# A change to a kernel

A Trainium2 kernel in raw Bass. Each change is traced through the code before it is run; then its result is given, and at the end why.

## The inputs

From the reference program:

~~~python
D_MODEL = 1024
BATCH = 1
SEQ = 256
DEPTH = 1
D_PLE = 256
M_HEADS = 4
M_QK = 128
M_V = 256
M_WIDTH = M_HEADS * M_V
M_CHUNK = 64
CONV_W = 4
A_HEADS = 8
A_DH = 64
A_WIDTH = A_HEADS * A_DH
IDX_HEADS = 8
IDX_DH = 64
TOPK_MAX = 256
Q_BLOCK = 128
REL_BUCKETS = 32
REL_MAX_DIST = 128
D_MIX = M_WIDTH + A_WIDTH
EPS = 1e-6
PROJ_SIZES = [
    M_HEADS * M_QK,
    M_HEADS * M_QK,
    M_WIDTH,
    M_WIDTH,
    M_WIDTH,
    2 * M_HEADS,
    A_WIDTH,
    A_WIDTH,
    A_WIDTH,
    A_WIDTH,
    IDX_HEADS * IDX_DH,
    IDX_DH,
    IDX_HEADS,
]
PROJ_TOTAL = int(sum(PROJ_SIZES))
SPLIT_POINTS = [int(v) for v in np.cumsum(PROJ_SIZES)[:-1]]
DEPTH_2 = 2
N_MIXERS = 4
GATHER_CHUNK = 16
MAX_POS_OFFSET = 4096
MLA_HEADS = 8
MLA_NOPE = 128
MLA_ROPE = 64
MLA_V = 128
MLA_Q_RANK = 256
MLA_KV_RANK = 256
ROPE_BASE = 10000.0
MOBA_HEADS = 8
MOBA_HD = 128
MOBA_BLOCK = 256
MOBA_TOPK = 3
NSA_HEADS = 8
NSA_GROUPS = 2
NSA_HD = 128
NSA_CMP_LEN = 32
NSA_CMP_STRIDE = 16
def setup_inputs(seed=0):
    out = dict(first_inputs(seed))
    for name, value in second_inputs(seed + 1).items():
        if name != "x":
            out[name + "_2"] = value
    return out
def setup_inputs(seed=0):
    import zlib
    import numpy as np
    out = dict(_drawn_inputs(seed))
    spreads = {}
    factors = {'ffn_conv_b_2': 8.0, 'mla_q_norm_2': 8.0, 'mla_kv_norm_2': 8.0}
    for name, (base, spread) in spreads.items():
        noise = np.random.default_rng([zlib.crc32(name.encode()), seed]).standard_normal(out[name].shape)
        drawn = base * np.exp(spread * noise) if base else spread * noise
        out[name] = __import__('jax').numpy.asarray(drawn.astype(out[name].dtype))
    for name, factor in factors.items():
        out[name] = (out[name] * factor).astype(out[name].dtype)
    return out
~~~

## The kernel

This version passes the check below. Parts that the changes do not touch are left out, as marked.

~~~python
import numpy as np
import concourse.bass as bass
from concourse import mybir
from contextlib import ExitStack
BIG = 1e30
COLS = [("norm_in", 8), ("conv_w", 32), ("fconv_w", 132), ("fconv_b", 44), ("q_norm", 2), ("kv_norm", 2),
        ("mod_b", 96), ("c", 8), ("b_gate", 2), ("inv_freq", 1), ("sign", 1), ("nf", 8), ("ln", 64)]
CONSTS = [("ident", 128), ("ones", 256), ("cm", 256), ("cmT", 256)]
def spans(table):
    out, at = {}, 0
    for name, n in table:
        out[name] = (at, at + n)
        at += n
    return out, at
COL_AT, NCOL = spans(COLS)
CONST_AT, NCONST = spans(CONSTS)
LAG = 1
DELAY = 2
P0, P1, P2, P3, P4, P5 = 0, .5, .25, 0, 0, .0
SHARE = 0.5
D1 = 1.05
# ... lines 22 to 27 stand in the diff
        self.sem, self.count, self.items, self.seen = sem, 0, [], {}
    def wait(self, tokens):
        for t in tokens:
            if t is None:
                continue
            if isinstance(t, list):
                self.wait(t)
                continue
            sem, value = t
            if self.seen.get(sem.name, 0) < value:
                self.seen[sem.name] = value
                self.items.append((None, (sem, value), None, None, 0))
    def op(self, tokens, fn, *args, **kw):
        self.wait(tokens)
        self.count += 1
        self.items.append((fn, args, kw, self.sem, 1))
        return self.sem, self.count
    def quiet(self, tokens, fn, *args, **kw):
        self.wait(tokens)
        self.items.append((fn, args, kw, None, 0))
    def dma(self, tokens, sem, value, fn, *args, **kw):
        self.wait(tokens)
        self.items.append((fn, args, kw, sem, 16))
        return sem, value
    def emit(self, eng):
        for fn, args, kw, sem, by in self.items:
            if fn is None:
                eng.wait_ge(*args)
            elif sem is None:
                fn(*args, **kw)
            else:
                fn(*args, **kw).then_inc(sem, by)
# ... lines 60 to 62 left out
        self.ap, self.free = ap, []
# ... lines 64 to 76 left out
        s.free = tokens
        self.spots.insert(0, s)
        return s
    def get(self):
        s = min((x for x in self.spots if x.free is not None), key=lambda x: x.since)
        s.last, s.free = s.free, None
        return s
def build(nc, D, out):
    f32, f32r, i32 = mybir.dt.float32, mybir.dt.float32r, mybir.dt.int32
    ALU, ACT, AX = mybir.AluOpType, mybir.ActivationFunctionType, mybir.AxisListType
    MUL, ADD, SUB, MAX, MIN = ALU.mult, ALU.add, ALU.subtract, ALU.max, ALU.min
    ctx = ExitStack()
    with ctx:
        def sb(name, cols, dt=f32):
            return ctx.enter_context(nc.sbuf_tensor(name, [128, cols], dt))
        def sem(name):
            return ctx.enter_context(nc.semaphore(name))
        P, V, A, G, S = (Queue(sem(n)) for n in ("s_pe", "s_dve", "s_act", "s_pool", "s_sp"))
        ve, ac, po, pe = nc.vector, nc.scalar, nc.gpsimd, nc.tensor
# ... lines 96 to 98 left out
        for i, r_ in enumerate(raw.spots):
            r_.sem, r_.count = sem(f"s_w{i}"), 0
        def more_raw(ap, tokens):
            r_ = raw.add(ap, tokens)
            r_.sem, r_.count = sem(f"s_w{len(raw.spots) - 1}"), 0
        wsp = sb("wsp", NW * 2048, f32r)
        parts_ = Turn([wsp[:, i * 2048:(i + 1) * 2048] for i in range(NW)])
        def load(src, n=1024):
            s = raw.get()
            s.count += 16
            return s, S.dma(s.last, s.sem, s.count, nc.sync.dma_start, s.ap[:, 0:n], src)
        def rows(name, off, n):
            return load(bass.AP(D[name].tensor, off, [[0, 128], [1, n]]), n)
        class Stream:
# ... lines 113 to 115 left out
            def fetch(self):
                name, u, n = self.plan[len(self.ready) + len(self.loads)]
                self.loads.append(load(D[name][u][:, 0:n], n))
            def prepare(self):
# ... lines 120 to 126 left out
                self.ready.append([name, u, w, hi, lo, [th, tr], r, n])
            def low(self):
                name, u, w, hi, lo, toks, r, n = self.ready[self.lows]
                self.turn += self.pool
                if self.turn >= 1:
                    self.turn -= 1
                    tl = G.op(toks, po.tensor_tensor, lo, r.ap[:, 0:n], hi.bitcast(f32), SUB)
# ... lines 134 to 162 left out
            def beside(self, gen, rate):
                t = [gen, rate, 0.0]
                self.tasks.append(t)
                return t
# ... lines 167 to 171 left out
        psum = Turn([ctx.enter_context(nc.psum_tensor(f"ps{i}", [128, 512], f32))[:, :] for i in range(8)])
        cst = sb("cst", NCONST)
        cols = sb("cols", NCOL)
        X = sb("X", 2048)[:, :].rearrange("p (t n) -> p t n", t=2)
# ... lines 176 to 186 left out
        gscr = nc.dram_tensor("gscr", [8, 128, 383], f32, kind="Internal").ap()
# ... lines 188 to 205 left out
        class Parts:
# ... lines 207 to 212 left out
            def part(self, a, b):
# ... lines 214 to 216 left out
        s_in = [sem(f"s_in{i}") for i in range(7)]
        s_rb = sem("s_rb")
        xsrc = D["x"].rearrange("(t p) n -> t p n", t=2)
        t_x = [S.dma([], s_in[2], 16, nc.sync.dma_start, X[:, 0, :], xsrc[0])]
        t_cst = S.dma([], s_in[0], 16, nc.sync.dma_start, cst[:, 0:384], D["consts"][:, 0:384])
        t_x.append(S.dma([], s_in[5], 16, nc.sync.dma_start, X[:, 1, :], xsrc[1]))
        t_cols = S.dma([], s_in[1], 16, nc.sync.dma_start, cols[:, :], D["cols"])
        relb = tiny(8)
# ... lines 225 to 228 left out
        def plan(name, n, cols_=1024):
            units.extend((name, u, cols_) for u in range(n))
# ... lines 231 to 240 left out
        units.extend(("w_out", u, 1024) for u in range(6, 12))
# ... lines 242 to 245 left out
        for g in range(2):
            units.extend([("mla_uk", g, 1024), ("mla_uq", 2 * g, 1024), ("mla_uq", 2 * g + 1, 1024)])
        plan("mla_o", 8)
        for i in range(2):
            if i == 1:
                plan("moba_v", 8)
                for h in range(0, 8, 2):
                    for n_ in ("q", "k"):
                        units.extend((f"moba_{n_}", h + e, 1024) for e in range(2))
                plan("moba_o", 8)
            for u in range(11):
                for n_ in ("a", "b"):
                    units.extend((f"ffn_{n_}{i}", 2 * u + e, 1024) for e in range(2))
                if u:
                    units.extend((f"ffn_o{i}", 2 * u - 2 + e, 1024) for e in range(2))
            units.extend((f"ffn_o{i}", 20 + e, 1024) for e in range(2))
        W = Stream(units)
        for _ in range(3):
            W.fetch()
        t_cst2 = S.dma([], s_in[6], 16, nc.sync.dma_start, cst[:, 384:NCONST], D["consts"][:, 384:NCONST])
        def mm(tokens, o, l, r, start, stop, mark=False, group=True):
            if mark:
                return P.op(tokens, pe.matmul, o, l, r, start=start, stop=stop)
            P.quiet(tokens, pe.matmul, o, l, r, start=start, stop=stop)
        def mm3(tokens, o, l, r, start, stop, mark=False):
            (lh, ll), (rh, rl) = l, r
            mm(tokens, o, lh, rh, start, False)
            mm([], o, lh, rl, False, False)
            return mm([], o, ll, rh, False, stop, mark)
        def proj_b(x, nk, name, first, blocks, evac, outer=False):
            per = 8 // nk
            if outer:
                got = [W.next(name, first + j) for j in range(2)]
                b = psum.get()
# ... lines 280 to 289 left out
            for j in range(2 if outer else 0, blocks):
                if j % per == 0:
                    w, hi, lo, tw = W.next(name, first + j // per)
                if j % 2 == 0:
                    b = psum.get()
# ... lines 295 to 303 left out
        def proj_a(x, nk, name, first, blocks, evac, tail=False, before=None):
            nq = nk // 2
            for cb in range(blocks):
                bs = [psum.get(), psum.get()]
# ... lines 308 to 329 left out
        def split(f, hi, lo, tokens, pool=False):
            t1 = A.op(tokens, ac.copy, hi, f)
            if pool:
                t2 = G.op([t1], po.tensor_tensor, lo, f, hi.bitcast(f32), SUB)
# ... lines 334 to 336 left out
        def transposed(src, deps, dst, nk, scale=None, shift=None, need=None, order=None, apart=False):
# ... lines 338 to 340 left out
            def low_part():
                k, s, t1 = pending.pop(0)
                if k == 4:
                    t2 = G.op([t1], po.tensor_tensor, dst.lo2[k // 2], s.ap, dst.hi2[k // 2].bitcast(f32), SUB)
# ... lines 345 to 349 left out
            if apart:
                for k in range(0, nk, 2):
                    banks[k] = psum.get()
                    for i in range(2):
                        P.quiet([dep(0, k), banks[k].last, t_cst], pe.transpose,
                                banks[k].ap[:, i * 256:i * 256 + 128], src(0, k + i), ID)
            for k in order or range(0, nk, 2):
                b = banks[k] if apart else psum.get()
                for i in range(2):
                    for t in range(1 if apart else 0, 2):
                        o = b.ap[:, i * 256 + t * 128:i * 256 + (t + 1) * 128]
                        if i == 1 and t == 1:
                            last = P.op([dep(t, k), b.last, t_cst], pe.transpose, o, src(t, k + i), ID)
                        else:
                            P.quiet([dep(t, k), b.last, t_cst], pe.transpose, o, src(t, k + i), ID)
                if scale is None:
# ... lines 366 to 368 left out
                elif shift is None:
                    t1 = [A.op([last, need], ac.activation, dst.hi[k + i], b.ap[:, i * 256:(i + 1) * 256],
                               ACT.Copy, scale=scale(k + i)) for i in range(2)]
                    for i in range(2):
                        t2 = V.op([t1, need], ve.scalar_tensor_tensor, dst.lo[k + i], b.ap[:, i * 256:(i + 1) * 256],
                                  scale(k + i), dst.hi[k + i].bitcast(f32), MUL, SUB)
                        dst.dep[k + i] = [t1, t2]
                    b.free = [t2]
                else:
                    s = wk.get()
                    for i in range(2):
                        o, f = s.ap[:, i * 256:(i + 1) * 256], b.ap[:, i * 256:(i + 1) * 256]
                        if k == 6:
                            t1 = A.op([last, s.last, need], ac.activation, o, f, ACT.Identity, bias=shift(k + i),
                                      scale=scale(k + i))
                        else:
                            t1 = V.op([last, s.last, need], ve.tensor_scalar, o, f, scale(k + i), shift(k + i),
# ... lines 386 to 388 left out
                    pending.append((k, s, t1))
# ... lines 390 to 397 left out
        def rsqrt(src, o, n, scale, eps, tokens):
            t = V.op(tokens, ve.tensor_scalar, o, src, scale, eps, MUL, ADD)
            return G.op([t, t_hn], po.tensor_tensor, o, o, half_neg[:, 0:n], ALU.pow)
# ... lines 401 to 404 left out
                return V.op(tokens, ve.tensor_copy, o, i)
            return A.op(tokens, ac.copy, o, i)
        XT = Parts(XTr, 0, 8)
        qkT = grid(take(2048), 8)
        GTf = take(2048)
        GT = grid(GTf, 2)
        aqk = grid(take(2048), 8)
        azT = grid(take(1024), 4)
        iqT = grid(take(1024), 4)
        ikT = take(256)
        mv = take(2 * 4 * 258).rearrange("p (t h n) -> p t h n", t=2, h=4)
        avf = take(1024)
        av = grid(avf, 2)
        scr = take(2816)
        MX = Parts(ra, 0, 12)
        TB = grid(ra[:, 6144:8192], 8)
        sel, onehot = azT[0:4, 0:2, :].rearrange("p k n -> p (k n)"), av[0:32, 0, 0:384]
        ss = tiny(2)
# ... lines 423 to 433 stand in the diff
        S.dma([], s_in[3], 32, nc.sync.dma_start, posi[:, 0:256],
              bass.AP(D["pos_r"].tensor, 0, [[0, 128], [1, 256]]))
        S.dma([], s_in[3], 48, nc.sync.dma_start, posi[:, 256:258], D["pos_c"])
# ... lines 437 to 452 stand in the diff
        ct = V.op([ct], ve.scalar_tensor_tensor, cact, cact, 1.0, cc_, ADD, MUL)
        ct = V.op([ct], ve.tensor_scalar, cact, cact, 0.5, None, MUL)
        t_mod = {}
        MCi = [[tiny(32), tiny(16)], [tiny(32), tiny(16)]]
        r2_used = {}
        ones_r = sb("ones_r", 128, f32r)
        mr = sb("mr", 1024, f32r)
        t_or = A.op([t_cst], ac.copy, ones_r[:, :], ones[:, 0:128])
        def modulation():
            done, mr_free = [], []
            for i in range(2):
                mc, ab = MCi[i]
                for m in range(6):
                    pa = pp_ = None
                    for k in range(8):
                        w, tw = load(D["mod_w"][(i * 6 + m) * 8 + k])
                        if k % 2 == 0:
                            if k == 0:
# ... lines 471 to 475 left out
                        elif k == 1:
                            pp_ = A.op([tw, ct, done], ac.activation, acc[1], w.ap, ACT.Copy, scale=cact[:, k:k + 1])
                            w.free = [pp_]
                        else:
                            t1 = A.op([tw, ct], ac.activation, w.ap, w.ap, ACT.Copy, scale=cact[:, k:k + 1])
                            pp_ = G.op([t1, pp_], po.tensor_tensor, acc[1], acc[1], w.ap, ADD)
                            w.free = [pp_]
                        yield
                    t0 = G.op([pa, pp_], po.tensor_tensor, acc[0], acc[0], acc[1], ADD)
# ... lines 485 to 490 left out
                    if row:
                        br, tb = rows("mod_b", i * 6144 + m * 1024, 1024)
                    for cb in range(2):
# ... lines 494 to 501 left out
                        b = psum.get()
                        if row:
                            mm([t2, t_or, b.last], b.ap, ones_r[:, :], mr[:, 0:512], True, False)
                            last = mm([], b.ap, ones_r[:, :], mr[:, 512:1024], False, True, True)
                            t = V.op([last, tb, r2_used.get(r) if i else None], ve.tensor_tensor, R2[:, r, cs],
                                     b.ap, br.ap[:, cs], ADD)
                        else:
                            for k in range(4):
                                o = b.ap[:, 2 * k:2 * k + 2]
                                mm([t2, t_or, b.last], o, mr[:, k * 128:(k + 1) * 128], ones_r[:, 0:2], True, False)
                                last = mm([], o, mr[:, 512 + k * 128:640 + k * 128], ones_r[:, 0:2], False, True,
# ... lines 513 to 522 left out
                    elif m in (1, 4):
# ... lines 524 to 526 left out
                        if n >= 0:
                            g_, b_ = K("ln", n * 16, 8), K("ln", n * 16 + 8, 8)
                            o_ = ab[:, 0:8] if m == 1 else ab[:, 8:16]
                            t = V.op([t], ve.tensor_tensor, o_, a_, b_, MUL)
                            t = V.op([t], ve.tensor_tensor, s_, s_, o_, ADD)
                        else:
                            g_ = K("nf", 0, 8)
                        t = V.op([t], ve.tensor_tensor, a_, a_, g_, MUL)
                        t_mod[i, m] = [t]
                    yield
        mod = W.beside(modulation(), R[0])
        def until(key):
            while key not in t_mod:
                next(mod[0])
            return t_mod[key]
        d_b1 = {}
        def ev_iq(j, n, b, last):
            if j < 4:
                t = A.op([last], ac.activation, iqT[:, j:j + 2, :], grid(b.ap, 2), ACT.Copy)
                d_b1["iq", j] = d_b1["iq", j + 1] = t
            else:
                t = A.op([last], ac.activation, ikT, b.ap[:, 0:256], ACT.Copy)
# ... lines 549 to 554 stand in the diff
            c = slice(k * 96, (k + 1) * 96)
            last = mm3([tw, XT.dep[k], bw.last], bw.ap[0:96, 0:256], (hi[:, c], lo[:, c]), (XT.hi[k], XT.lo[k]),
                       k == 0, k == 7, k == 7)
        W.done(w, last)
        srow = scr[0:4, 1536:2816]
        ARr, FS, BC, MR, NM = (srow[:, i * 256:(i + 1) * 256] for i in range(5))
        iwT = wk.get()
        iw = tiny(16)
        t_fs = V.op([last, t_cols], ve.tensor_scalar, FS, bw.ap[32:36, 0:256], K("b_gate", 1)[0:4, :], None, ADD)
        t_iT = A.op([t_fs, iwT.last], ac.activation, iwT.ap[64:72, 0:256], bw.ap[64:72, 0:256], ACT.Copy,
                    scale=8.0 ** -0.5)
        t_li = V.op([t_iT], ve.tensor_scalar, ARr, bw.ap[0:4, 0:256], K("b_gate", 0)[0:4, :], None, ADD)
        bw.free = [t_li]
        t_nm, t_ar, t_bm = [], [], []
        def gates():
            t = V.op([t_fs], ve.scalar_tensor_tensor, BC, FS, -1.0, FS, MUL, MAX)
            yield
            t = A.op([t], ac.activation, BC, BC, ACT.Exp, scale=-1.0)
            yield
            t = V.op([t], ve.tensor_scalar, BC, BC, 1.0, None, ADD)
            t2 = V.op([t_fs], ve.tensor_scalar, FS, FS, 0.0, None, MIN)
            yield
            t = A.op([t], ac.activation, BC, BC, ACT.Ln)
            yield
            t = V.op([t, t2], ve.tensor_tensor, FS, FS, BC, SUB)
            t = V.op([t, t_cst], ve.tensor_tensor_scan, BC, ones[0:4, 0:256], FS, 0.0, MUL, ADD)
            yield
            t = V.op([t, t_li], ve.tensor_tensor, ARr, ARr, BC, SUB)
            t_ar.append(t)
            t = V.op([t], ve.tensor_tensor_scan, MR, ARr, ARr, 0.0, MAX, MAX)
# ... lines 585 to 591 stand in the diff
            for t in range(2):
                P.quiet([t_bm, b.last, t_cst], pe.transpose, b.ap[:, t * 4:t * 4 + 4],
                        MR[:, t * 128:(t + 1) * 128], ID[0:4, 0:4])
                last = P.op([t_ar], pe.transpose, b.ap[:, 8 + t * 4:12 + t * 4],
                            ARr[:, t * 128:(t + 1) * 128], ID[0:4, 0:4])
            t_em = A.op([last], ac.activation, em, b.ap[:, 0:8], ACT.Exp, scale=-1.0)
            t_ac = V.op([t_em], ve.tensor_copy, acol, b.ap[:, 8:16])
            b.free = [t_ac]
            return t_em, t_ac
        wsel = [None, None]
        t_sel = [None, None]
        def indexer():
            yield
            b = psum.get()
            for t in range(2):
                last = P.op([t_iT, b.last, t_cst], pe.transpose, b.ap[:, t * 8:t * 8 + 8],
                            iwT.ap[64:72, t * 128:(t + 1) * 128], ID[64:72, 64:72])
            iwT.free = [last]
            t_iw = A.op([last], ac.copy, iw, b.ap[:, 0:16])
            b.free = [t_iw]
            for t in range(2):
                n = 128 * (t + 1)
                sc = [scr[:, (2 * t + q) * 256:(2 * t + q) * 256 + 256] for q in range(2)]
                prev = None
                for hs in ((0, 2), (1, 3), (4, 6), (5, 7)):
                    b = psum.get()
                    for e, h in enumerate(hs):
                        r = slice(64 * (h % 2), 64 * (h % 2) + 64)
                        last = mm([d_b1["iq", h // 2], d_b1["ik"], b.last], b.ap[:, e * n:(e + 1) * n],
                                  iqT[r, h // 2, t * 128:(t + 1) * 128], ikT[r, 0:n], True, True, e == 1)
                    s = wk.get()
                    t1 = A.op([last, s.last], ac.activation, s.ap[:, 0:2 * n], b.ap[:, 0:2 * n], ACT.Relu,
                              scale=0.125)
                    b.free = [t1]
                    for e, h in enumerate(hs):
                        prev = V.op([t1, t_iw, prev, t_cst2, tg], ve.scalar_tensor_tensor, sc[0][:, 0:n],
# ... lines 628 to 639 left out
                t_sel[t] = V.op([t1, t_cst2], ve.tensor_tensor, sc[1][:, 0:n], sc[1][:, 0:n],
# ... lines 641 to 643 left out
        idx = W.beside(indexer(), 1.0)
# ... lines 645 to 651 left out
        def ev_mqk(j, n, b, last):
            fr = []
            s, th = wk.get(), wk.get()
            t0 = [A.op([last, s.last, t_cols], ac.activation, s.ap[:, i * 256:(i + 1) * 256],
                       b.ap[:, i * 256:(i + 1) * 256], ACT.Copy, scale=K("conv_w", 24 + j + i)) for i in range(n)]
            for i in range(n):
                fr.append(conv(s.ap[:, i * 256:(i + 1) * 256], b.ap[:, i * 256:(i + 1) * 256], j + i,
                               t0))
            t = A.op([fr, th.last], ac.activation, th.ap, s.ap, ACT.Tanh, scale=0.5)
# ... lines 661 to 666 left out
        W.pool = P1
        proj_b(XT, 8, "w_mqk", 0, 8, ev_mqk)
        W.pool = P2
        d_mv, d_av, d_g = {}, {}, {}
        t_one = [G.op([], po.memset, mv[:, t, :, 256:257], 1.0) for t in range(2)]
# ... lines 672 to 682 left out
        def mlstm():
            t_em, t_ac = gate_columns()
            yield
            for h in range(4):
                ST = []
                for j in range(2):
                    n = 256 - 128 * j
                    b = psum.get()
                    mm([t_nm, t_misc, b.last], b.ap[:, 0:n], sel[:, h * 128:h * 128 + 128],
                       NM[:, j * 128:256], True, True)
                    last = mm([d_b1["qk", 4 + h], d_b1["qk", h]], b.ap[:, 256:256 + n],
# ... lines 694 to 702 left out
                    ST.append((s, t1))
                    yield
                for t in range(2):
                    b = psum.get()
                    for j in range(t + 1):
                        c = (t - j) * 128
                        last = mm([ST[j][1], d_mv[j, h], t_one, b.last], b.ap[:, 0:257], ST[j][0].ap[:, c:c + 128],
# ... lines 710 to 716 left out
                    t1 = A.op([t1], ac.activation, o, b.ap[:, 0:256], ACT.Copy, scale=rdn[:, i:i + 1])
                    b.free = [t1]
                    s = pt.get()
                    d_h[i] = A.op([t1, s.last], ac.activation, s.ap, o, ACT.Square, accum_out=hss[:, i:i + 1])
# ... lines 721 to 726 left out
        W.finish(gts)
        lstm = W.beside(mlstm(), D1)
        def ev_aqk(j, n, b, last):
            t = A.op([last], ac.activation, aqk[:, j:j + 2, :], grid(b.ap, 2), ACT.Copy,
                     scale=0.125 if j < 4 else 1.0)
# ... lines 732 to 742 left out
        def ev_az(j, n, b, last):
            o = azT[:, j:j + 2, :]
            t = A.op([last], ac.activation, o, grid(b.ap, 2), ACT.Tanh, scale=0.5)
# ... lines 746 to 749 left out
        def attention(score, add_bias, value, dh, finish, may=lambda h: True, lag=3, ahead=None):
            items = [(h, t) for h in range(8) for t in range(2)]
            Ps, PTs, outs = {}, {}, {}
            def first(i):
                h, t = items[i]
                n = 128 * (t + 1)
                b = psum.get()
# ... lines 757 to 761 left out
                t2 = V.op([t1], ve.tensor_reduce, nmx[:, i:i + 1], p, AX.X, MAX, negate=True)
                t3 = A.op([t2], ac.activation, p, p, ACT.Exp, bias=nmx[:, i:i + 1], accum_out=smx[:, i:i + 1])
                Ps[i] = s, t3
            def norm(i):
                s, t3 = Ps[i]
                p = s.ap[:, 0:128 * (items[i][1] + 1)]
                t4 = V.op([t3], ve.reciprocal, smx[:, i:i + 1], smx[:, i:i + 1])
                t5 = V.op([t4], ve.tensor_scalar, p, p, smx[:, i:i + 1], None, MUL)
                Ps[i] = s, t5
            def second(i):
                h, t = items[i]
                s, tk = Ps[i]
                b = psum.get()
# ... lines 775 to 782 left out
            def third(i):
# ... lines 784 to 786 left out
                if t == 0 and h % per == 0:
                    outs["b"] = psum.get()
                b = outs["b"]
                r0 = (h % per) * dh
                for j in range(t + 1):
                    vt, l = value(j, h)
                    last = mm([tk, vt, b.last], b.ap[r0:r0 + dh, t * 128:(t + 1) * 128], l,
# ... lines 794 to 815 left out
        def score1(h, t, n, b):
            r = slice(64 * (h % 2), 64 * (h % 2) + 64)
            return mm([d_b1["aqk", h // 2], d_b1["aqk", 4 + h // 2], b.last], b.ap[:, 0:n],
                      aqk[r, h // 2, t * 128:(t + 1) * 128], aqk[r, 4 + h // 2, 0:n], True, True, True)
        bmt = Turn([scr[:, 1024 + q * 256:1280 + q * 256] for q in range(5)])
# ... lines 821 to 823 left out
        def ahead1(h, t):
            n = 128 * (t + 1)
            s = bmt.get()
            biases.append((s, G.op([t_TB, t_sel[t], s.last], po.tensor_tensor, s.ap[:, 0:n],
                                   TB[:, h, 256 - n:256].bitcast(f32), wsel[t][:, 0:n], ADD)))
# ... lines 829 to 843 left out
        dsa = W.beside(attention(score1, bias1, lambda j, h: (d_av[j], av[:, j, h * 64:(h + 1) * 64]), 64, fin1,
                                 ahead=ahead1), D2)
        def ev_moz(t, cb, b, last):
            c, z = cb // 2, cb % 2
            g = GT[:, t, c * 512:(c + 1) * 512]
            if not z:
                d_g[t, c] = A.op([last, dXT], ac.activation, g, b.ap, ACT.Tanh, scale=0.5)
                return [d_g[t, c]]
            if t == 0:
                mns[c] = rows("m_norm", c * 512, 512)
            mn, tmn = mns[c]
            s = wk.get()
            t1 = A.op([last, s.last], ac.activation, s.ap, b.ap, ACT.Tanh, scale=0.5)
            t2 = V.op([t1], ve.scalar_tensor_tensor, s.ap, s.ap, 1.0, b.ap, ADD, MUL)
            t3 = V.op([t2, d_g[t, c]], ve.scalar_tensor_tensor, g, g, 1.0, s.ap, ADD, MUL)
            s.free = [t3]
            t4 = V.op([t3, tmn], ve.tensor_tensor, g, g, mn.ap[:, 0:512], MUL)
            if t == 1:
                mn.free = [t4]
            d_g[t, c] = t4
# ... lines 864 to 866 left out
        proj_a(XT, 8, "w_moz", 0, 2, ev_moz)
        def gated(c):
            for t in range(2):
                for h in (2 * c, 2 * c + 1):
                    o = hm[:, t * 4 + h, :]
                    d = V.op([t_r, d_g[t, c]], ve.scalar_tensor_tensor, o, o, hss[:, t * 4 + h:t * 4 + h + 1],
                             GT[:, t, h * 256:(h + 1) * 256], MUL, MUL)
                d_hm[t] = d
        def gated_out(c):
            m = MX.part(4 * c, 4 * c + 4)
            m.hi2, m.lo2 = MX.hi2[2 * c:2 * c + 2], MX.lo2[2 * c:2 * c + 2]
            transposed(lambda t, k: hm[:, t * 4 + 2 * c + k // 2, (k % 2) * 128:(k % 2) * 128 + 128], d_hm, m, 4)
            MX.dep[4 * c:4 * c + 4] = m.dep
        d_hm = [None, None]
        gated(0)
        proj_a(XT, 8, "w_moz", 8, 2, lambda t, cb, b, l: ev_moz(t, 2 + cb, b, l),
               before=lambda cb, q: gated_out(0) if (cb, q) == (0, 1) else None)
        gated(1)
# ... lines 885 to 891 stand in the diff
                gated_out(1)
                W.finish(dsa)
            if q == 4:
                d = split(pT.rearrange("p k n -> p (k n)"), PT2.hi2[0], PT2.lo2[0], [t_misc, MX.dep[8:12]])
                PT2.dep = [d, d]
        PT2 = Parts(ra, 6144, 2)
        proj_a(MX, 12, "w_out", 0, 1, ev_wo, False, before_out)
        pl = {}
        PL = aqk.rearrange("p k n -> p (k n)").rearrange("p (t n) -> p t n", t=2)
        ple_end = []
        def ev_ple(t, cb, b, last):
            o = PL[:, t, cb * 512:(cb + 1) * 512]
            t1 = A.op([last, MX.dep[8:12]], ac.copy, o, b.ap)
            pl[t, cb] = t1
            ple_end[:] = [last]
            return [t1]
        proj_a(PT2, 2, "w_ple", 0, 2, ev_ple)
        cosT, sinT, posf = scr[:, 0:256], scr[:, 256:512], scr[:, 512:770]
        dist = grid(scr[:, 770:1282], 2)
        t_tab, t_dist = [], []
        def tables():
            t_pf = V.op([t_misc, MX.dep[8:12]], ve.tensor_copy, posf, posi[:, 0:258])
# ... lines 914 to 921 left out
            for tab, quarter in ((sinT, 0.0), (cosT, 0.25)):
# ... lines 923 to 938 left out
                t_tab.append(t1)
# ... lines 940 to 946 left out
            t_dist.append(t1)
        tbl = W.beside(tables(), 1.0)
        proj_a(MX, 12, "w_out", 6, 1, lambda t, cb, b, l: ev_wo(t, 1, b, l), True)
        transposed(lambda t, k: X[:, t, k * 128:(k + 1) * 128], d_r, XT, 8, apart=True)
# ... lines 951 to 956 left out
        def rms_finish(t):
            t2 = V.op([d_x[t]], ve.tensor_scalar, X[:, t, 0:512], X[:, t, 0:512], fs[:, 2 * t:2 * t + 1], None, MUL)
            t3 = A.op([d_x[t]], ac.activation, X[:, t, 512:1024], X[:, t, 512:1024], ACT.Copy,
                      scale=fs[:, 2 * t:2 * t + 1])
            d_x[t] = {0: t2, 1: t3}
        def ev_gate(t, cb, b, last):
            s = wk.get()
            t1 = A.op([last, s.last], ac.activation, s.ap, b.ap, ACT.Tanh, scale=0.5)
            t2 = V.op([t1, pl[t, cb]], ve.scalar_tensor_tensor, s.ap, s.ap, 1.0, PL[:, t, cb * 512:(cb + 1) * 512],
                      ADD, MUL)
            o = X[:, t, cb * 512:(cb + 1) * 512]
            t3 = V.op([t2, XT.dep], ve.scalar_tensor_tensor, o, s.ap, 0.5, o, MUL, ADD)
            s.free = [t3]
# ... lines 970 to 972 left out
            d_x1[t][cb] = A.op([t3, fq.last], ac.activation, fq.ap, o, ACT.Square,
                               accum_out=fs[:, 2 * t + cb:2 * t + cb + 1])
# ... lines 975 to 984 left out
        W.pool = P3
        ALPHA = 4.0 ** 0.25
        st = tiny(24)
        mv2 = tiny(8)
        def modulated(i, which, deps):
            m = MCi[i][0]
            a, s_ = (8, 0) if which == 0 else (24, 16)
            transposed(lambda t, k: X[:, t, k * 128:(k + 1) * 128], deps, XT, 8,
                       lambda k: m[:, a + k:a + k + 1], lambda k: m[:, s_ + k:s_ + k + 1], [until((i, 1 if which == 0 else 4))], apart=True)
        d_g2 = [None, None]
        def gain(name, off, bias):
            dep = XT.dep
            for n in range(1 + bias):
                g, tg_ = rows(name, off + n * 1024, 1024)
                tg_ = A.op([tg_], ac.activation, g.ap, g.ap, ACT.Copy, scale=ALPHA)
                d_g2[0] = V.op([dep, d_g2[0], tg_], ve.tensor_tensor, X[:, 0, :], X[:, 0, :], g.ap, ADD if n else MUL)
                d_g2[1] = G.op([dep, d_g2[1], tg_], po.tensor_tensor, X[:, 1, :], X[:, 1, :], g.ap, ADD if n else MUL)
                g.free = [d_g2[0], d_g2[1]]
                yield
                yield
        d_z = [None, None]
        later = []
        def resid(r, i, t, cb, b, last):
            W.finish(gn)
            cs = slice(cb * 512, (cb + 1) * 512)
            s = wk.get()
# ... lines 1011 to 1016 stand in the diff
            if cb == 0 and r == 0:
                t2 = V.op([t1, d_g2[t]], ve.tensor_tensor, x, x, s.ap, ADD)
                s.free = [t2]
                V.op([t2], ve.bn_stats, st[:, 2 * t * 6:2 * t * 6 + 6], x)
            elif cb == 0:
                t2 = G.op([t1, d_g2[t]], po.tensor_tensor, x, x, s.ap, ADD)
                later.append((s, t2))
            else:
                t2 = V.op([t1, d_g2[t]], ve.tensor_tensor, x, x, s.ap, ADD)
                s.free = [t2]
                t3 = V.op([t2], ve.bn_stats, st[:, (2 * t + 1) * 6:(2 * t + 1) * 6 + 6], x)
                t2 = t3
                if r:
                    s, t2 = later.pop(0)
                    s.free = [t2]
                    t2 = V.op([t2, t3], ve.bn_stats, st[:, 2 * t * 6:2 * t * 6 + 6], X[:, t, 0:512])
# ... lines 1033 to 1045 stand in the diff
            ln_finish(1)
            return [normed[0], normed[1]]
        gp = Turn([ra[:, q * 1024:(q + 1) * 1024] for q in range(3)])
        def ffn(i):
            outs = [[psum.get() for _ in range(2)] for _ in range(2)]
            held = []
            def second(u, last_one):
                g, dg = held.pop(0)
                W.still = last_one
                if last_one:
                    got = [W.next(f"ffn_o{i}", 2 * u + e) for e in range(2)]
                for t, e in ((0, 0), (0, 1), (1, 0), (1, 1)) if last_one else ((0, 0), (1, 0), (0, 1), (1, 1)):
                    if last_one:
                        w, hi, lo, tw = got[e]
                    elif t == 0:
                        w, hi, lo, tw = W.next(f"ffn_o{i}", 2 * u + e)
                    k0 = u == 0 and e == 0
                    k1 = last_one and e == 1
                    if True:
                        c = slice(e * 256 + t * 128, e * 256 + (t + 1) * 128)
                        cl = slice(512 + e * 256 + t * 128, 512 + e * 256 + (t + 1) * 128)
                        for cb in range(2):
                            cs = slice(cb * 512, (cb + 1) * 512)
                            last = mm3([tw, dg, outs[t][cb].last], outs[t][cb].ap, (g.ap[:, c], g.ap[:, cl]),
                                       (hi[:, cs], lo[:, cs]), k0, k1, k1 or (t == 1 and cb == 1))
                            if k1:
                                outs[t][cb].free = resid(1, i, t, cb, outs[t][cb], last)
                    if t == 1 and not last_one:
                        W.done(w, last)
                if last_one:
                    W.done(got[0][0], last)
                    W.done(got[1][0], last)
# ... lines 1078 to 1083 stand in the diff
                                b.ap[:, q * 256:(q + 1) * 256], ACT.Identity, bias=K("fconv_b", i * 22 + 2 * u + q),
                                scale=K("fconv_w", i * 66 + 44 + 2 * u + q)) for q in range(2)]
                    fr = []
                    for q in range(2):
                        hb = b.ap[:, q * 256:(q + 1) * 256]
                        o = s.ap[:, q * 256:(q + 1) * 256]
                        t1 = t1s
                        for j2 in (1, 0):
                            sh = 2 - j2
                            t1 = V.op([t1], ve.scalar_tensor_tensor, o[:, sh:256], hb[:, 0:256 - sh],
                                      K("fconv_w", i * 66 + 22 * j2 + 2 * u + q), o[:, sh:256], MUL, ADD)
                        fr.append(t1)
                    hold["a"] = s, A.op(fr, ac.activation, s.ap, s.ap, ACT.Gelu_apprx_tanh)
                    return fr
                def evb(j, n, b, last):
                    s, t1 = hold["a"]
                    g = gp.get()
                    t2 = V.op([last, t1], ve.tensor_tensor, s.ap, s.ap, b.ap, MUL)
                    d = split(s.ap, g.ap[:, 0:512], g.ap[:, 512:1024], [t2, g.last], pool=True)
                    s.free = [d[1]]
                    held.append((g, d))
# ... lines 1105 to 1111 left out
        gn = W.beside(gain("norm_final", 0, False), 0.7)
# ... lines 1113 to 1121 left out
        def ev_cq(t, cb, b, last):
            t1 = None
            s = wk.get()
            for c in range(2):
                t1 = A.op([last, s.last], ac.activation, s.ap[:, c * 256:(c + 1) * 256],
                          b.ap[:, c * 256:(c + 1) * 256], ACT.Square,
                          accum_out=cs4[:, 2 * t + c:2 * t + c + 1])
# ... lines 1129 to 1136 left out
        def rope(o, b, last):
# ... lines 1138 to 1140 left out
            t3 = G.op([t1, t2], po.tensor_tensor, o, s.ap[:, 0:256], s.ap[:, 256:512], ADD)
            s.free = [t3]
            return t2, t3
        d_kr = []
        def ev_kr(j, n, b, last):
            t2, t3 = rope(kr, b, last)
            d_kr.append(t3)
# ... lines 1148 to 1159 left out
        proj_a(CT.part(2, 4), 2, "mla_uv", 0, 2, ev_v)
        def ev_q(j, n, b, last):
# ... lines 1162 to 1168 left out
            t2, t3 = rope(qr[:, p, :], b, last)
            d_qr[p] = t3
            return [t2]
        def score2(h, t, n, b):
            r = slice(64 * (h % 2), 64 * (h % 2) + 64)
            mm([d_q[h], d_k[h], b.last], b.ap[:, 0:n], qT[:, h, t * 128:(t + 1) * 128], kT[:, h, 0:n], True, False)
            return mm([d_qr[h // 2], d_kr], b.ap[:, 0:n], qr[r, h // 2, t * 128:(t + 1) * 128], kr[r, 0:n],
# ... lines 1176 to 1186 left out
        for g in range(2):
            proj_b(CT.part(2, 4), 2, "mla_uk", g, 4, lambda j, n, b, l: ev_k(4 * g + j, n, b, l))
            proj_b(CT.part(0, 2), 2, "mla_uq", 2 * g, 8, lambda j, n, b, l: ev_q(8 * g + j, n, b, l))
            if g == 0:
                mt = W.beside(mla, D3)
# ... lines 1192 to 1199 left out
        mla_end = (P.sem, P.count)
        d1 = layer_norm()
        mod[1] = R[4]
        modulated(0, 1, d1)
        W.pool = P4
        gn = W.beside(gain("ln", 0, True), 0.7)
# ... lines 1206 to 1210 left out
        d2 = layer_norm()
        mod[1] = R[5]
        modulated(1, 0, d2)
        W.pool = P5
        gn = W.beside(gain("ln", 2048, True), 0.7)
        def ev_q3(j, n, b, last):
            t1 = A.op([last], ac.activation, qT[:, j:j + 2, :], grid(b.ap, 2), ACT.Copy, scale=128.0 ** -0.5)
            d_q[j] = d_q[j + 1] = t1
            return [t1]
        def score3(h, t, n, b):
            return mm([d_q[h], d_k[h], b.last], b.ap[:, 0:n], qT[:, h, t * 128:(t + 1) * 128], kT[:, h, 0:n],
                      True, True, True)
        def bias3(h, t, n, b, p, toks_):
            return V.op([toks_, t_dist], ve.scalar_tensor_tensor, p, dist[:, t, 0:n], -(2.0 ** -(h + 1)),
                        b.ap[:, 0:n], MUL, ADD)
        proj_a(XT, 8, "moba_v", 0, 2, ev_v)
        extra_end.append(extra.free)
        moba = W.beside(attention(score3, bias3, val2, 128, fin2, lambda h: d_k[h] is not None), D4)
        d_k[0:8] = [None] * 8
        OT.dep[0:8] = [None] * 8
        for h in range(0, 8, 2):
            proj_b(XT, 8, "moba_q", h, 2, lambda j, n, b, l: ev_q3(h + j, n, b, l))
            proj_b(XT, 8, "moba_k", h, 2, lambda j, n, b, l: ev_k(h + j, n, b, l))
        proj_a(OT, 8, "moba_o", 0, 2, lambda t, cb, b, l: resid(0, 1, t, cb, b, l), True,
               with_heads(moba))
        d1 = layer_norm()
        mod[1] = R[6]
        modulated(1, 1, d1)
# ... lines 1239 to 1253 stand in the diff
            S.emit(eng)
        @block.gpsimd
        def _(eng):
            G.emit(eng)
        @block.scalar
        def _(eng):
            A.emit(eng)
        @block.vector
        def _(eng):
            V.emit(eng)
        @block.tensor
        def _(eng):
            P.emit(eng)
def constants():
    c = np.zeros((128, NCONST), np.float32)
    def put(name, a):
        c[:a.shape[0], CONST_AT[name][0]:CONST_AT[name][0] + a.shape[1]] = a
    put("ident", np.eye(128, dtype=np.float32))
# ... lines 1272 to 1297 left out
def layout(I):
# ... lines 1299 to 1306 left out
    o["consts"], o["sel"], o["onehot"] = constants()
# ... lines 1308 to 1324 left out
    put("ln", col(np.stack([a["ln_g_2"], a["ln_b_2"]], 2).reshape(-1)))
# ... lines 1326 to 1328 left out
    cut = np.cumsum([0, 512, 512, 1024, 1024, 1024, 8, 512, 512, 512, 512, 512, 64, 8])
    mq, mk, m_v, mo, mz, mif, aq, ak, a_v, az, iq, ik, iw = (w[:, cut[i]:cut[i + 1]] for i in range(13))
# ... lines 1331 to 1346 left out
    o["ln"] = np.ascontiguousarray(np.stack([a["ln_g_2"], a["ln_b_2"]], 2).reshape(4, 2048))
# ... lines 1348 to 1357 left out
    for g in range(2):
        parts.append(w[:, 4 * g:4 * g + 4, 0:128].reshape(256, 512))
# ... lines 1360 to 1372 left out
def kernel(**inputs):
# ... lines 1374 to 1377 left out
    D = {k[3:]: nc.dram_tensor(k, v.shape, mybir.dt.from_np(v.dtype), kind="ExternalInput").ap()
# ... lines 1379 to 1383 left out
~~~

## The check

Each version is built for the chip and then run in the instruction-level simulator with its race detector on. The run must end, and the outputs must be finite and agree with the reference within bounds. A version can fail by a data race, a semaphore race, a deadlock, NaN or inf, wrong values, a read of memory that it has not written, or a refusal by the build. The simulator fills memory that was never written with NaN and refuses most reads of bytes that still belong to an earlier tile.

## Change 1, to the kernel above

~~~diff
--- before.py
+++ after.py
@@ -22,6 +22,7 @@
 D2 = 1.4
 D3 = 2.0
 D4 = 1.1
+D5 = 0.6
 R = [.85, .85, .85, .85, .85, .85, .85]
 class Queue:
     def __init__(self, sem):
@@ -423,11 +424,11 @@
         Y = GT
         dU = []
         for t in range(2):
-            t1 = V.op([t_x[t]], ve.tensor_tensor, Y[:, t, :], X[:, t, :], X[:, t, :], MUL)
-            t1 = V.op([t1], ve.tensor_reduce, ss[:, t:t + 1], Y[:, t, :], AX.X, ADD) if t == 1 else \
-                A.op([t1], ac.activation, Y[:, t, :], Y[:, t, :], ACT.Copy, accum_out=ss[:, t:t + 1])
+            t1 = A.op([t_x[t]], ac.activation, Y[:, t, :], X[:, t, :], ACT.Square, accum_out=ss[:, t:t + 1])
             t1 = rsqrt(ss[:, t:t + 1], ss[:, t:t + 1], 1, 1.0 / 1024, 1e-6, [t1])
-            dU.append(V.op([t1], ve.tensor_scalar, Y[:, t, :], X[:, t, :], ss[:, t:t + 1], None, MUL))
+            t2 = V.op([t1], ve.tensor_scalar, Y[:, t, 0:512], X[:, t, 0:512], ss[:, t:t + 1], None, MUL)
+            t3 = A.op([t1], ac.activation, Y[:, t, 512:1024], X[:, t, 512:1024], ACT.Copy, scale=ss[:, t:t + 1])
+            dU.append({0: t2, 1: t3})
         transposed(lambda t, k: Y[:, t, k * 128:(k + 1) * 128], dU, XT, 8, lambda k: K("norm_in", k), need=[t_cols],
                    apart=True)
         S.dma([], s_in[3], 16, nc.sync.dma_start, relb[0:32, :], D["rel_bias"])
@@ -437,16 +438,6 @@
         S.dma([], s_in[3], 64, nc.sync.dma_start, onehot, D["onehot"])
         S.dma([], s_in[3], 80, nc.sync.dma_start, sel, D["sel"])
         t_misc = S.dma([], s_in[3], 96, nc.sync.dma_start, pT, D["pT"].rearrange("(k p) n -> p k n", k=2))
-        b = psum.get()
-        last = mm([t_cst, t_cst2, t_misc, b.last], b.ap[0:8, 0:384], relb[0:32, :], onehot, True, True, True)
-        grow = scr[0:8, 0:384]
-        t = V.op([last], ve.tensor_copy, grow, b.ap[0:8, 0:384])
-        b.free = [t]
-        part = grow.ap[0][0]
-        tg = G.dma([t], s_in[4], 16, nc.gpsimd.dma_start, gscr,
-                   bass.AP(grow.tensor, grow.offset, [[part, 8], [0, 128], [1, 383]]))
-        t_TB = G.dma([tg], s_rb, 16, nc.gpsimd.dma_start, TB.bitcast(f32),
-                     bass.AP(gscr.tensor, 127, [[382, 128], [128 * 383, 8], [1, 256]]))
         cact = tiny(8)
         cc_ = K("c", 0, 8)
         ct = A.op([t_cols], ac.activation, cact, cc_, ACT.Tanh, scale=0.5)
@@ -549,6 +540,16 @@
                 d_b1["ik"] = t
             return [t]
         proj_b(XT, 8, "w_iq", 0, 5, ev_iq, True)
+        b = psum.get()
+        last = mm([t_cst, t_cst2, t_misc, b.last], b.ap[0:8, 0:384], relb[0:32, :], onehot, True, True, True)
+        grow = scr[0:8, 0:384]
+        t = V.op([last], ve.tensor_copy, grow, b.ap[0:8, 0:384])
+        b.free = [t]
+        part = grow.ap[0][0]
+        tg = G.dma([t], s_in[4], 16, nc.gpsimd.dma_start, gscr,
+                   bass.AP(grow.tensor, grow.offset, [[part, 8], [0, 128], [1, 383]]))
+        t_TB = G.dma([tg], s_rb, 16, nc.gpsimd.dma_start, TB.bitcast(f32),
+                     bass.AP(gscr.tensor, 127, [[382, 128], [128 * 383, 8], [1, 256]]))
         w, hi, lo, tw = W.next("w_g", 0)
         bw = psum.get()
         for k in range(8):
@@ -585,7 +586,7 @@
             yield
             t_nm.append(V.op([t], ve.tensor_scalar, NM, MR, -1.0, None, MUL))
             t_bm.append(V.op(t_nm, ve.tensor_tensor, MR, MR, BC, ADD))
-        gts = W.beside(gates(), 0.6)
+        gts = W.beside(gates(), D5)
         em, acol = tiny(8), tiny(8)
         def gate_columns():
             b = psum.get()
@@ -885,7 +886,7 @@
         d_r = [{}, {}]
         def ev_wo(t, cb, b, last):
             o = X[:, t, cb * 512:(cb + 1) * 512]
-            d_r[t][cb] = V.op([last, dU], ve.tensor_tensor, o, o, b.ap, ADD)
+            d_r[t][cb] = V.op([last], ve.tensor_tensor, o, o, b.ap, ADD)
             return [d_r[t][cb]]
         def before_out(cb, q):
             if q == 2:
@@ -1011,6 +1012,8 @@
             t1 = V.op([last, until((i, 5 if r else 2)), s.last], ve.tensor_tensor, s.ap, b.ap, R2[:, r, cs], MUL)
             if t == 1 and cb == 1:
                 ln_finish(0)
+                if final:
+                    final_gain(G, po, 0, 512, 1024)
             if i == 0 and t == 1 and cb == 1:
                 r2_used[r] = [t1]
             x = X[:, t, cs]
@@ -1033,13 +1036,25 @@
                 m = mv2[:, t * 4:t * 4 + 4]
                 t1_ = V.op([t2], ve.bn_aggr, m[:, 0:2], st[:, t * 12:(t + 1) * 12].rearrange("p (c s) -> p c s", c=2))
                 d_z[t] = rsqrt(m[:, 1:2], m[:, 2:3], 1, 1.0, 1e-5, [t1_])
+                if t and final:
+                    final_gain(V, ve, 0, 0, 512)
             return [t1]
         normed = {}
-        def ln_finish(t):
+        final = []
+        s_out = sem("s_out")
+        sent = []
+        def final_gain(q, eng, t, c0, c1):
+            (g, tg_), (bb, tb_) = final
+            x = X[:, t, c0:c1]
+            t1 = q.op([normed[t][0], normed[t][1], tg_], eng.tensor_tensor, x, x, g.ap[:, c0:c1], MUL)
+            t1 = q.op([t1, tb_], eng.tensor_tensor, x, x, bb.ap[:, c0:c1], ADD)
+            sent.append(S.dma([t1], s_out, 16 * len(sent) + 16, nc.sync.dma_start,
+                              out[t * 128:(t + 1) * 128, c0:c1], x))
+        def ln_finish(t, cut=512):
             m = mv2[:, t * 4:t * 4 + 4]
             t2 = V.op([d_z[t]], ve.tensor_scalar, m[:, 3:4], m[:, 0:1], m[:, 2:3], -1.0, MUL, MUL)
-            t3 = V.op([t2], ve.tensor_scalar, X[:, t, 0:512], X[:, t, 0:512], m[:, 2:3], m[:, 3:4], MUL, ADD)
-            t4 = A.op([t2], ac.activation, X[:, t, 512:1024], X[:, t, 512:1024], ACT.Identity, bias=m[:, 3:4],
+            t3 = V.op([t2], ve.tensor_scalar, X[:, t, 0:cut], X[:, t, 0:cut], m[:, 2:3], m[:, 3:4], MUL, ADD)
+            t4 = A.op([t2], ac.activation, X[:, t, cut:1024], X[:, t, cut:1024], ACT.Identity, bias=m[:, 3:4],
                       scale=m[:, 2:3])
             normed[t] = {0: t3, 1: t4}
         def layer_norm():
@@ -1078,6 +1093,8 @@
                 g.free = [last]
             for u in range(11):
                 hold = {}
+                if i and u == 8:
+                    final.extend([rows("ln", 6144, 1024), rows("ln", 7168, 1024)])
                 def eva(j, n, b, last):
                     s = wk.get()
                     t1s = [A.op([last, s.last, t_cols], ac.activation, s.ap[:, q * 256:(q + 1) * 256],
@@ -1239,15 +1256,10 @@
         gn = W.beside(gain("ln", 4096, True), 0.7)
         parts_.add(ra[:, 4096:6144], [(P.sem, P.count)])
         ffn(1)
-        d2 = layer_norm()
-        g, tg_ = rows("ln", 6144, 1024)
-        bb, tb_ = rows("ln", 7168, 1024)
-        s_out = sem("s_out")
-        for t in range(2):
-            t1 = V.op([*d2[t].values(), tg_], ve.tensor_tensor, X[:, t, :], X[:, t, :], g.ap, MUL)
-            t1 = V.op([t1, tb_], ve.tensor_tensor, X[:, t, :], X[:, t, :], bb.ap, ADD)
-            S.dma([t1], s_out, 16 * (t + 1), nc.sync.dma_start, out[t * 128:(t + 1) * 128, :], X[:, t, :])
-        S.wait([(s_out, 32)])
+        ln_finish(1, 704)
+        final_gain(G, po, 1, 704, 1024)
+        final_gain(V, ve, 1, 0, 704)
+        S.wait(sent[-1:])
         block = ctx.enter_context(nc.Block())
         @block.sync
         def _(eng):
~~~

### Trace

1. Hunks in order.
- `D5 = 0.6`: a constant.
- Input norm: A squares X into Y (=GT) with a sum into `ss`; the scaling splits, V columns 0:512 and A 512:1024; `dU` becomes dicts.
- The relative-bias block (relb, onehot, `scr[0:8, 0:384]`, gscr, TB, `s_in[4]`, `s_rb`, one bank) moves after `proj_b(... "w_iq" ...)`.
- `gates()` rate is D5.
- `ev_wo` drops `dU`.
- `resid` gains final calls; `final_gain`, `sent` and `cut` appear; `s_out` moves earlier.
- `ffn` takes two `rows` at `i and u == 8`.
- The tail becomes `ln_finish(1, 704)`, two `final_gain` calls and `S.wait(sent[-1:])`.

2. Rate: the old call was `W.beside(gates(), 0.6)` and D5 is 0.6. Nothing changes.

3. Input norm, t=0. A waits `t_x[0]`, writes Y[:,0,:] and `ss[:,0:1]`. `rsqrt` issues V with `[t1]`, then G with `[t, t_hn]`, returning the G token. V writes Y[:,0,0:512] and A writes Y[:,0,512:1024], each waiting on that token. A's write over its own Square output follows A→V→G→A, so it is ordered by semaphores; V's write over the A output is as well. `ss` as a scale operand is read only after the G token. V never waits `t_x` directly, but the chain contains it. t=1 uses column 1 and Y[:,1,:], the same way. Square with `accum_out` is legal on A and the result is the sum of squares, scaled by 1/1024 with eps 1e-6, as before.

4. Can `transposed` take dicts in `dU`? The helper `dep` is in omitted lines. The printed call `transposed(..., d_r, XT, 8, apart=True)` passes `d_r = [{}, {}]` filled at keys cb 0 and 1 for the same 512-column halves, and `layer_norm` returns `[normed[0], normed[1]]`, also keyed 0 and 1. So dict entries with exactly these keys are an accepted form.

5. Who else reads `dU`? `Queue.wait` would unpack a dict into its keys and fail at `sem.name`. The one printed use, `[last, dU]` in `ev_wo`, is removed. Omitted lines could hold another; none is printed.
Does `ev_wo` still follow A's read of X[:, t, 512:1024]? V there overwrites X after `last`. The P queue waited on the A token before transposing Y, and `last` is a much later P increment; the Trainium skill says matmuls complete in program order. A's read was complete before the transposes, so V's write is ordered after it. V's own read is an earlier V instruction, and its token was also waited on by P. Closed.

6. Moved block. P: `mm([t_cst, t_cst2, t_misc, b.last], b.ap[0:8, 0:384], ...)`. Its operands `relb` and `onehot` (av[0:32,0,0:384]) arrive under `s_in[3]` = 96, the last of six increments. Does anything between the old and new places overwrite them? `ev_iq` writes only iqT and ikT, separate `take` areas. The av evacuations wait on matmuls emitted after this one, so the onehot read stays first. `sel` in azT is not touched by the block.
Names: outside the block, `tg` and `t_TB` are first used inside `indexer()` and `ahead1`, both created later, so they are bound. `last` is rebound by the w_g loop before `t_fs` uses it. `modulation` is a generator with its own `t`, `last`, `b`.

7. Does `grow` collide in scr? It is partitions 0-7, columns 0:384; `srow` is columns 1536:2816. The indexer uses `(2t+q)*256`, columns 0:1024, and its printed V op waits `tg`, at which point the gscr DMA has finished reading grow. The second DMA waits `tg` before reading gscr, and TB readers wait `t_TB`. TB at ra 6144:8192 was a DMA target before, with no printed writer between the two places; what `acc` in modulation aliases is left out.
Could G sitting behind the DMA wait for V, V for P, form a cycle? Each op waits only tokens already returned when it is emitted, so the wait graph follows emission order and has no cycle.

8. Final rows. In `ffn(1)` at u=8, `final` becomes two pairs (slot, token). Offsets 6144 and 7168 fall in row 3 of the 4×2048 "ln", its gain and its bias. Each slot has its own semaphore and running count, so its token is exact. These slots never get `free` set, so they cannot be overwritten before the last gains. Does the raw pool run dry? `get` would raise on an empty minimum. The pool size and the stream's fetch limit are left out; by then `more_raw` may have enlarged the pool. The `m_norm` rows and the modulation bias row show that extra rows are held beside the stream earlier. This cannot be settled from printed lines.

9. When is `final` truthy? Inside ffn(1), `resid` is called only under `k1`, requiring `last_one`; the moba_o calls to `resid` precede ffn(1). ffn(0) has i=0. So only the last `second` sees it, in order t0cb0, t0cb1, t1cb0, t1cb1.
- t0cb0: G adds X[:,0,0:512].
- t0cb1: V adds 512:1024, bn_stats on both halves, `d_z[0]`; t is 0, so no gain.
- t1cb0: G adds X[:,1,0:512].
- t1cb1: `ln_finish(0)`, then `final_gain(G, po, 0, 512, 1024)`; later `d_z[1]`, then `final_gain(V, ve, 0, 0, 512)`.

10. `ln_finish(0)`: V waits `d_z[0]`, which follows both bn_stats, hence both writes of X[:,0]. A's half waits V's t2. The G gain waits `normed[0][0]`, `normed[0][1]` and the row token, multiplies, then waits its own count before adding bb; this is the Pool wait the Trainium skill asks for between dependent GpSimd instructions. All operands are SBUF, which G can access. The DMA waits that add. V's half uses disjoint columns, with its own wait between mul and add.
The local names in `final_gain` do not disturb `x`, `s` or `t1` in `resid`; `x = X[:, t, cs]` follows the call anyway.

11. Tail: `ln_finish(1, 704)` has V on 0:704, A on 704:1024. Both wait on t2 after `d_z[1]`, and both halves of X[:,1] were written before its statistics. G gains 704:1024, V gains 0:704, each waiting both normed tokens. Together they cover 1024 columns once, with matching output slices. Nothing else calls `ln_finish(1)` for this layer, since `d2 = layer_norm()` is gone.

12. `s_out`: values are 16, 32, 48, 64 over four DMAs in flight together. A partial value would be ambiguous, since the Trainium skill says shared-semaphore counts can be filled by the other transfer. The only wait is `sent[-1:]`, value 64, the full total, so all four must land. S has its weight loads emitted ahead of these DMAs: the last `W.next` precedes them, and no units remain after ffn_o1.

13. Scope: `final`, `final_gain` and `s_out` are assigned before the first call to `resid`, and the old `sem("s_out")` is removed, so the name is not taken twice.

14. Weighing: no race, missing wait or coverage gap appears in printed lines. The riskiest new access is G's in-place gain on X[:,0,512:1024] during the last projection, closed by `[normed[t][0], normed[t][1], tg_]`. The leftover doubts are an unseen `dU` use and the raw pool being emptied by two held slots, which would stop the build. The forecast is a pass.

Verdict before the run: it passes the check (chance of passing: 88 in 100).

### Result

The version passed the check.

## Why change 1 passed

A near version failed with a semaphore race:

~~~text
SemaphoreRace: SP (I-818) waits for semaphore $121 s_out >= 16, which can be met by SP (I-809) (incremented it to 16) and also by SP (I-815) (incremented it to 64): on hardware the wait may pass after either.
~~~

From that version to this one:

~~~diff
--- before.py
+++ after.py
@@ -1260,5 +1260,5 @@
         final_gain(G, po, 1, 704, 1024)
         final_gain(V, ve, 1, 0, 704)
-        S.wait(sent)
+        S.wait(sent[-1:])
         block = ctx.enter_context(nc.Block())
         @block.sync
~~~

The output DMAs are where this change could most easily break. The change turns two stores into four on one semaphore: `16 * len(sent) + 16` gives 16, 32, 48 and 64, and no store waits for an earlier one. The line that keeps it right is `S.wait(sent[-1:])`, which asks only for 64. That value needs all four full increments, so it has one meaning whichever store lands first.

The near version has `S.wait(sent)`. `Queue.wait` walks the list and emits a wait for each value that exceeds `self.seen`, so SP waits at 16 first. The message says that `s_out >= 16` "can be met by SP (I-809) (incremented it to 16) and also by SP (I-815) (incremented it to 64)". I-809 and I-815 are likely the first and last stores. The rule is in the message and agrees with the DMA page: DMAs finish independently, and only the full total of a shared semaphore says that all have landed.

The near version still goes on to wait for 64, so the early wait guards no access of its own. Harm on a chip from it is unlikely; not run.

The trace in hindsight. The forecast was right. Step 12 decided it: values 16 to 64, one wait at 64. Step 10 states the Pool rule too widely: the GPSIMD page asks for that wait where a different Q7 core wrote the partitions, and here each core reads back its own.

Steps 4, 5, 7 and 8 touch left-out lines: the helper `dep`, another use of `dU`, the alias of `acc`, and the raw pool's size. The pass settles that the dict form is accepted, that no unseen use of `dU` breaks, that the two held row slots do not empty the pool, and that the moved block does not clash in the simulator.

To carry over. When a change puts several unordered DMAs on one semaphore, check that every wait on it counts each increment that is ordered neither after the wait nor after the increments that the wait counts; a wait that leaves such an increment out can be met by it.
